# A change to a kernel

A Trainium2 kernel in raw Bass. Each change is traced through the code before it is run; then its result is given, and at the end why.

## The inputs

From the reference program:

~~~python
D_MODEL = 1024
BATCH = 1
SEQ = 512
DEPTH = 2
N_A = DEPTH // 2
N_B = DEPTH - N_A
DIFF_HEADS = 8
DIFF_HEAD_DIM = 64
DIFF_V_DIM = 2 * DIFF_HEAD_DIM
DIFF_QK_WIDTH = DIFF_HEADS * 2 * DIFF_HEAD_DIM
DIFF_V_WIDTH = DIFF_HEADS * DIFF_V_DIM
MLA_HEADS = 8
MLA_NOPE = 128
MLA_ROPE = 64
MLA_V = 128
Q_LORA = 384
KV_LORA = 256
D_FF = 4 * D_MODEL
ROPE_THETA = 10000.0
EPS = 1e-6
SUBLN_EPS = 1e-5
Q_BLOCK = 128
DEPTH_2 = 1
HEAD_DIM = 64
MIX_WIDTH = D_MODEL
GROUP_WIDTH = MIX_WIDTH // 4
CONV_WIDTH = 3
POOL_WINDOWS = (2, 4, 8, 16)
POOL_GROUP = GROUP_WIDTH // len(POOL_WINDOWS)
DSA_HEADS = GROUP_WIDTH // HEAD_DIM
IDX_HEADS = 8
IDX_DIM = 64
DSA_TOPK_MAX = 256
MOBA_HEADS = GROUP_WIDTH // HEAD_DIM
MOBA_BLOCK = 256
MOBA_TOPB_MAX = 3
REL_BUCKETS = 32
REL_MAX_DIST = 128
N_ATTN_HEADS = DSA_HEADS + MOBA_HEADS
D_FF_2 = -(-8 * D_MODEL // (3 * 256)) * 256
PLE_DIM = 256
MOBA_Q_BLOCK = 64
RMS_EPS = 1e-6
IN_COLS = sum(SPLIT_SIZES)
_drawn_inputs = setup_inputs
def setup_inputs(seed=0):
    out = dict(first_inputs(seed))
    for name, value in second_inputs(seed + 1).items():
        if name != "x":
            out[name + "_2"] = value
    return out
def setup_inputs(seed=0):
    import zlib
    import numpy as np
    out = dict(_drawn_inputs(seed))
    spreads = {}
    factors = {'lambda_q2': 8.0,
     'kv_in_norm_g': 7.063,
     'kv_norm_g': 7.062,
     'q_norm_g': 8.0,
     'pool_scale_2': 2.68,
     'g_ple_2': 23.573}
    for name, (base, spread) in spreads.items():
        noise = np.random.default_rng([zlib.crc32(name.encode()), seed]).standard_normal(out[name].shape)
        drawn = base * np.exp(spread * noise) if base else spread * noise
        out[name] = __import__('jax').numpy.asarray(drawn.astype(out[name].dtype))
    for name, factor in factors.items():
        out[name] = (out[name] * factor).astype(out[name].dtype)
    return out
~~~

## The kernel

This version passes the check below. Parts that the changes do not touch are left out, as marked.

~~~python
from contextlib import ExitStack
import numpy as np
import concourse.bass as bass
from concourse import mybir
F32 = mybir.dt.float32
F32R = mybir.dt.float32r
BF16 = mybir.dt.bfloat16
ALU = mybir.AluOpType
ACT = mybir.ActivationFunctionType
AX = mybir.AxisListType
P = 128
S = 512
QT = S // P
# ... lines 14 to 16 left out
HEADS = 8
# ... lines 18 to 27 left out
    at = 0
# ... lines 29 to 53 left out
SSQ = [sum(ADDED[:n]) for n in range(N_NORMS + 1)]
STATS = [n if n < 7 else n - 1 for n in range(N_NORMS)]
QKV_STEPS = range(5, 12)
# ... lines 57 to 62 stand in the diff
    return c is not None and c % 3 != 2
def score_banks(n):
    return 0 if n <= SWAP else 2
# ... lines 66 to 79 left out
QUARTERS = [slice(KD // 4 * 256 * j, KD // 4 * 256 * (j + 1)) for j in range(4)]
FIRST, SECOND = slice(0, KD // 2 * 256), slice(KD // 2 * 256, KD * 256)
# ... lines 82 to 84 left out
POOL_GROUPS = ((0, slice(0, 64), 0, 2), (0, slice(64, 128), 1, 4), (1, slice(0, 64), 2, 8), (1, slice(64, 128), 3, 16))
# ... lines 86 to 89 left out
    pair, par = jb // 2, jb % 2
# ... lines 91 to 109 left out
ROWLEN = P * QT * (QT + 1) // 2
# ... lines 111 to 113 left out
def build(nc, wst, xT, gains, cos, sin, ident_in, mask_in, lam, pT_in, tab_in, buckets_in, pool_w_in, pool_fix_in, outT):
    ctx = ExitStack()
    with ctx:
        def sem(name):
            return ctx.enter_context(nc.semaphore(name))
        base = [(nc.sbuf_base + 31) // 32 * 32]
        top = nc.sbuf_usable_end
        def at(name, shape, dt, offset):
            return nc.alloc_sbuf_tensor_at(name, shape, dt, offset=offset)
# ... lines 123 to 134 left out
        xb_at = base[0]
# ... lines 136 to 158 left out
        negmin = sb("negmin", [P, 2, 8])
        rowsum, rinv = sb("rowsum", [P, 2, 8]), sb("rinv", [P, 2, QT])
        coef2, eps_o = sb("coef2", [P, 2, QT]), sb("eps_o", [P, HEADS, QT])
# ... lines 162 to 172 stand in the diff
        mask_row = at("mask_row", [P, S], F32, G + 64 * K)
        whi.append(at("whi_late", [P, CHUNK], F32R, G + 16 * K))
        wlo.append(at("wlo_late", [P, CHUNK], F32R, G + 24 * K))
# ... lines 176 to 180 left out
        squares0 = at("squares0", [P, KD, S], F32, xb_at + 16 * K)
# ... lines 182 to 186 left out
        cq2, ck2 = (at(n, [P, 2, S], F32, G + (20 + 4 * j) * K) for j, n in enumerate(("cq2", "ck2")))
        cv = at("cv", [P, QT, 256], F32, G + 28 * K)
        dq2, dk2 = (at(n, [P, 2, S], F32, G + (32 + 4 * j) * K) for j, n in enumerate(("dq2", "dk2")))
# ... lines 190 to 243 left out
        ps = [ctx.enter_context(nc.psum_tensor(f"ps{b}", [P, S], F32)) for b in range(8)]
# ... lines 245 to 252 left out
        bank_free = [sem(f"bank_free{b}") for b in range(4)]
# ... lines 254 to 268 left out
        xh_done = sem("xh_done")
# ... lines 270 to 281 left out
        rope_done = sem("rope_done")
        lam_done = sem("lam_done")
        kr_zero = sem("kr_zero")
        lam_exp = sem("lam_exp")
        score_done = sem("score_done")
# ... lines 287 to 292 stand in the diff
        kr_full = sem("kr_full")
        mask_done = sem("mask_done")
        mask_row_done = sem("mask_row_done")
# ... lines 296 to 300 left out
        tr_done = sem("tr_done")
        ptc_done = sem("ptc_done")
        o_done = sem("o_done")
# ... lines 304 to 309 left out
        ot_done = sem("ot_done")
# ... lines 311 to 358 left out
        def _(sp):
# ... lines 360 to 363 left out
            def load_pairs(c0, c1):
                with sp.Fori(0, (c1 - c0) // 2) as i:
                    for s in range(2):
# ... lines 367 to 382 stand in the diff
                sp.dma_start(raw[0][:, QUARTERS[j]], wst[0][:, QUARTERS[j]])\
                    .then_inc(first_full[j] if j < 3 else raw_full[0], 16)
# ... lines 385 to 395 left out
            for dst, src in consts:
                sp.dma_start(dst, src).then_inc(const_loaded, 16)
            for c in range(2, 6):
                load(c, c % 2)
            stage_diff(0)
            stage_diff(1)
            for c in range(6, 9):
                load(c, c % 2)
# ... lines 404 to 411 stand in the diff
            sp.wait_ge(rope_lo, 1)
            for hf in range(2):
                for row in (0, 64):
                    sp.dma_start(mla_kr[row + 32 * hf:row + 32 * hf + 32, :].bitcast(F32), k_eo_hi[0:32, hf, :].bitcast(F32))\
                        .then_inc(kr_full, 16)
                sp.dma_start(mla_kr_lo[32 * hf:32 * hf + 32, :].bitcast(F32), k_eo_lo[0:32, hf, :].bitcast(F32)).then_inc(kr_full, 16)
            sp.wait_ge(rope_lo, 5)
            for n in range(HEADS):
                tile = T["uq"] + 4 + n
                sp.wait_ge(bank_free[tile % 4], tile // 4 + 1)
                par, rows = n % 2, slice(32 * (n % 4), 32 * (n % 4) + 32)
# ... lines 423 to 425 left out
                for hf in range(2):
                    sp.dma_start(mla_qr[par][32 * hf:32 * hf + 32, :].bitcast(F32),
                                 qr_hi[2 * (n // 4) + hf][rows, :].bitcast(F32)).then_inc(mla_full[par], 16)
                    sp.dma_start(mla_qr[par][64 + 32 * hf:96 + 32 * hf, :].bitcast(F32),
                                 qr_lo[rows, 2 * (n // 4) + hf, :].bitcast(F32)).then_inc(mla_full[par], 16)
                if n >= 2:
                    sp.wait_ge(o_done, HEADS + n - 1)
# ... lines 433 to 458 left out
        def _(pe):
# ... lines 460 to 570 left out
            def broadcast(n, src=None):
                if src is None:
                    pe.wait_ge(rstd_t_done, n + 1)
                    src = rstd_t[:, 4 * n:4 * n + 4]
# ... lines 575 to 597 left out
            def mlp(stage, norm, xhi, xlo, hhi, hlo, x0, hid0, rows=False):
                c, t = C[stage], T[stage]
                def one_round(r, first):
                    for u in range(4):
# ... lines 602 to 606 left out
                        features((c + u) % 2, c + u + 8 * r, t + 2 * u, xhi, xlo, per=16, i=r, hook=hook,
                                 fresh=(xh_done, xl_done, x0) if first and u == 0 else None)
# ... lines 609 to 622 left out
            tokens(c % 2, c + 2, T["qkv"] + 4, xa_hi, xa_lo)
            for u in (3, 4):
                features((c + u) % 2, c + u, T["qkv"] + 2 * u, xa_hi, xa_lo)
# ... lines 626 to 632 stand in the diff
                elif (n, i) == (SWAP + 1, 0):
                    for comp in range(2):
                        pe.wait_ge(bank_free[2 + comp], CHUNK_USE[8] + 1)
# ... lines 636 to 646 stand in the diff
                w_hi, w_lo = (w[c % 2][:, :].rearrange("p (k m) -> p k m", k=KD) for w in (whi, wlo))
                b = CHUNK_BANKS[c] + u
                if 0 in halves:
                    pe.wait_ge(bank_free[b], CHUNK_USE[c])
                    if c == SWAP + 6:
                        pe.wait_ge(score_free[u], 4 * (SWAP + 1))
                for half in halves:
                    if is_rope(c):
                        m = slice(u * P, u * P + P)
# ... lines 656 to 658 left out
                    else:
                        q = slice((2 * u + half) * P, (2 * u + half + 1) * P)
# ... lines 661 to 665 left out
            def transposes(src, ready, n, part=range(QT), turned=False, into=PT):
                for j in part:
# ... lines 668 to 677 left out
                    mm.then_inc(tr_done, 1)
            def weighted(src, vals, head, n, taken):
# ... lines 680 to 686 left out
                mm.then_inc(o_done, 1)
# ... lines 688 to 697 left out
            def diff_weighted(n):
                if n % 2 == 0:
                    c = 3 * (n // 2) + 2
                    for u in range(2):
                        pe.wait_ge(bank_free[CHUNK_BANKS[c] + u], CHUNK_USE[c] + 1)
                weighted(pT[n % 2], v_tok, n, n, oc_done)
            def diff_step(n):
                c = head_chunk(n)
                if n == SWAP:
                    diff_scores(n + 1, 0)
                qkv_part(c, 0, (0, 1))
                diff_transposes(n, (0, 1, 2))
                if n != SWAP:
                    diff_scores(n + 1, 0)
                diff_transposes(n, (3,))
                qkv_part(c, 1, (0,))
                diff_scores(n + 1, 1)
# ... lines 715 to 723 stand in the diff
                if ks[0] == 0 and 0 in tiles:
                    if u == 1:
                        pe.wait_ge(wo_half, 1)
# ... lines 727 to 734 left out
                for a in tiles:
                    for k in ks:
                        m = slice(a * P, a * P + P)
# ... lines 738 to 810 left out
            for q in range(QT):
                for half in range(2):
                    tt = t + 8 + 2 * q + half
                    bank_ready(tt)
                    for k in range(2):
                        rows, cols = slice(q * P, q * P + P), slice(512 * half, 512 * half + 512)
# ... lines 817 to 835 left out
            def mla_weighted(par, n):
# ... lines 837 to 843 left out
                mm.then_inc(o_done, 1)
# ... lines 845 to 894 left out
            def index_scores(i):
                for hd in range(IDX_HEADS):
# ... lines 897 to 902 left out
                    rows = slice(64 * (hd % 2), 64 * (hd % 2) + 64)
                    pe.matmul(ps[tt % 4][:, 0:P * (i + 1)], iq[rows, hd // 2, P * i:P * i + P],
                              (ik_iw, ik_odd)[hd % 2][rows, 0:P * (i + 1)], start=True, stop=True).then_inc(tile_done, 1)
            def scores2(pair, tiles):
                jobs = (2 * pair, 2 * pair + 1)
                for i in tiles:
# ... lines 909 to 913 left out
                    for jb in jobs:
                        q, k, _, hd = JOBS[jb]
                        rows = slice(64 * (hd % 2), 64 * (hd % 2) + 64)
# ... lines 917 to 928 left out
            def weighted2(pair):
# ... lines 930 to 941 left out
                mm.then_inc(o_done, 1)
# ... lines 943 to 1030 left out
        def _(act):
            def hi(c0, j, t_before):
# ... lines 1033 to 1036 left out
                act.activation(whi[slot][:, :], raw[slot][:, :], ACT.Copy).then_inc(whi_done, 1)
            def bank_out(t, per=0, i=0):
                act.wait_ge(bank_free[t % 4], t // 4 + 1 + (per // 4) * i)
            def x_hi(dst, src, scale):
                act.activation(dst, src, ACT.Copy, scale=scale).then_inc(xh_done, 1)
# ... lines 1042 to 1060 left out
            act.activation(whi[1][:, FIRST], raw[1][:, FIRST], ACT.Copy).then_inc(first_hi, 1)
            square0(ORDER0[1])
            act.wait_ge(raw_full[1], 16)
            act.activation(whi[1][:, SECOND], raw[1][:, SECOND], ACT.Copy).then_inc(whi_done, 1)
# ... lines 1065 to 1068 left out
            def take_v(c, u):
                b = CHUNK_BANKS[c] + u
                act.wait_ge(tile_done, 2 * c + u + 1)
                for half in range(2):
                    q = 2 * u + half
# ... lines 1074 to 1086 stand in the diff
                    j = 4 * comp + i
                    act.wait_ge(nm_done, 8 * n + 2 * i + comp + 1)
                    if i == 0 and comp == 0 and n >= 2:
                        act.wait_ge(tr_done, 4 * (n - 1))
                    act.activation(probs[par][:, comp, OFF[i]:OFF[i] + P * (i + 1)], ps[banks + comp][:, 0:P * (i + 1)],
                                   ACT.Exp, bias=negmin[:, par, j:j + 1], scale=-1.0,
                                   accum_out=rowsum[:, par, j:j + 1]).then_inc(score_free[comp], 1)
            def copy_pT(pT, par, n, part=range(QT), src=PT):
                for j in part:
                    i = TR_ORDER[j]
                    act.wait_ge(tr_done, 4 * n + TR_BANK[j])
                    if j == 0 and not (isinstance(n, int) and n < 2):
                        act.wait_ge(o_done, n - 1)
                    act.activation(pT[par][:, OFF[i]:OFF[i] + P * (i + 1)], src[i],
                                   ACT.Copy).then_inc(ptc_done, 1)
            def diff_copy_o(par, n):
                act.wait_ge(o_done, n + 1)
                if not (isinstance(n, int) and n < 2):
                    act.wait_ge(ot_done, n - 1)
                act.activation(o_raw[par][:, :, :].rearrange("p a b -> p (a b)"), O_PS[:, :],
                               ACT.Copy).then_inc(oc_done, 1)
# ... lines 1108 to 1110 left out
                act.activation(o_sq[:, :], o_raw[par][:, :, :].rearrange("p a b -> p (a b)"), ACT.Square).then_inc(sqo_done, 1)
            def head_hi(dst, n, n0, scale):
                act.wait_ge(ot_done, n0 + n + 1)
# ... lines 1114 to 1119 stand in the diff
                    hi(c + 1, 0, 2 * c)
                elif n == HEADS - 2:
                    hi(C["wo_a"] + 1, 0, T["wo_a"])
                if n == HEADS - 2:
                    copy_pT(pT, n % 2, n, (0, 1, 2))
                    diff_exp(n + 1, 0)
                    copy_pT(pT, n % 2, n, (3,))
                elif n >= 0:
                    copy_pT(pT, n % 2, n)
                values = c is not None and not is_rope(c)
# ... lines 1130 to 1140 left out
                        take_v(c, 1)
                diff_exp(n + 1, 2)
                if n < 0:
# ... lines 1144 to 1149 stand in the diff
                diff_step(n)
            diff_square(0, HEADS - 2)
            c = C["wo_a"] + 2
            act.wait_ge(raw_full[c % 2], 16 * (c // 2 + 1))
            act.activation(whi[2][:, :], raw[c % 2][:, :], ACT.Copy).then_inc(whi_done, 1)
            copy_pT(pT, 1, HEADS - 1, src=PT_LAST)
# ... lines 1156 to 1159 left out
            def residual(stage, dst, gname, ahead=False):
                c, t = C[stage], T[stage]
                for u in range(4):
                    if u >= 3 * ahead:
                        hi(c + u + 1, 0, t + 2 * u)
                    if ahead and u == 1:
                        hi(c + 3, 0, t + 4)
# ... lines 1167 to 1169 left out
            def mlp(stage, hhi, dst, gname, rows=False):
                c, t = C[stage], T[stage]
                def one_round(r, first, last):
                    for u in range(4):
# ... lines 1174 to 1177 left out
                        if first and u == 2 and rows:
                            act.wait_ge(rows_mm, 1)
                            act.activation(bias_rows[0:HEADS, :], ps[PT0][0:HEADS, 0:ROWS], ACT.Copy).then_inc(rows_done, 1)
# ... lines 1181 to 1212 left out
            act.wait_ge(rope_done, 9)
            act.activation(k_eo_hi[0:32, :, :], k_eo[0:32, :, :], ACT.Copy).then_inc(rope_hi, 1)
# ... lines 1215 to 1229 left out
            for u in range(3):
                hi(c + u + 1, 0, t + 4 * u)
                if u < 2:
                    act.wait_ge(rope_done, 10 + u)
                    for j in (2 * u, 2 * u + 1):
                        act.activation(qr_hi[j][:, :], qr_eo[:, j, :], ACT.Copy).then_inc(rope_hi, 1)
            def mla_exp(par, n, tiles=range(QT)):
                for i in tiles:
                    b = (T["mla"] + i) % 4
                    act.wait_ge(nm_done, NM_DIFF + 4 * n + i + 1)
                    if i == 0 and not (isinstance(n, int) and n < 2):
                        act.wait_ge(tr_done, 4 * (HEADS + n - 1))
# ... lines 1242 to 1244 left out
            def mla_copy_pT(par, n):
                for j, i in enumerate(TR_ORDER):
                    act.wait_ge(tr_done, 4 * (HEADS + n) + TR_BANK[j])
                    if j == 0 and not (isinstance(n, int) and n < 2):
                        act.wait_ge(o_done, HEADS + n - 1)
                    act.activation(mla_pT[par][:, 0:i + 1, P * i:P * i + P],
                                   PT[i].rearrange("p (a b) -> p a b", a=i + 1),
                                   ACT.Copy).then_inc(ptc_done, 1)
            def mla_hi(par, n):
                act.wait_ge(o_done, HEADS + n + 1)
# ... lines 1255 to 1289 left out
            def exp2(pair, tiles):
                for i in tiles:
                    for jb in (2 * pair, 2 * pair + 1):
                        b, buf = T_JOB[jb][i] % 4, probs2[PROBS2[jb]]
                        act.wait_ge(nm_done, NM_MLA + 8 * pair + 2 * i + jb % 2 + 1)
                        if i == 0 and PROBS2_LAST[jb] is not None:
                            act.wait_ge(tr_done, 4 * (2 * HEADS + PROBS2_LAST[jb] + 1))
# ... lines 1297 to 1371 left out
            def half_high(c, half, t_before):
                act.wait_ge(raw_full[c % 2], 16 * (c // 2 + 1))
                act.wait_ge(tile_done, t_before)
                part, made = ((FIRST, half_hi), (SECOND, whi_done))[half]
                act.activation(whi[c % 2][:, part], raw[c % 2][:, part], ACT.Copy).then_inc(made, 1)
            def onto_residual(gname, n0, stage):
                def part(k):
                    done, order = (res_dve, RES_DVE) if k in RES_DVE else (res_pool, RES_POOL)
                    act.wait_ge(done, len(order) * n0 + order.index(k) + 1)
                    x_hi(xb_hi[:, k, :], h[:, k, :], g(gname, k))
# ... lines 1382 to 1402 left out
            def take_rstd(n):
                act.wait_ge(bc_done, n + 1)
                act.activation(rstd_f[:, :], BC[:, :], ACT.Copy).then_inc(rstd_f_done, 1)
            def gate_up(r, n):
                c, t = C[f"gu{r}"], T[f"gu{r}"]
                def pair(i, first=False):
                    for s in range(2):
# ... lines 1410 to 1422 left out
                        act.activation(xa_hi[:, 2 * i + s, :], hid_t[:, s, :], ACT.Copy).then_inc(hid_hi, 1)
# ... lines 1424 to 1463 left out
        def _(dve):
            def lo(c, slot):
                dve.wait_ge(whi_done, c + 1)
                dve.tensor_tensor(wlo[slot][:, :], raw[slot][:, :], whi[slot][:, :].bitcast(F32),
                                  ALU.subtract).then_inc(wlo_done, 1)
            def x_lo(dst, src, scale, dst_hi, n):
                dve.wait_ge(xh_done, n + 1)
                dve.scalar_tensor_tensor(out=dst, in0=src, scalar=scale, in1=dst_hi.bitcast(F32),
                                         op0=ALU.mult, op1=ALU.subtract).then_inc(xl_done, 1)
            def sum_squares(squares, n):
                dve.wait_ge(sq_done, SQ[n] + KD)
                dve.tensor_tensor(squares[:, 0:4, :], squares[:, 0:4, :], squares[:, 4:8, :], ALU.add).then_inc(ssq_done, 1)
                dve.wait_ge(ssq_done, SSQ[n] + 1)
                dve.tensor_tensor(squares[:, 0:2, :], squares[:, 0:2, :], squares[:, 2:4, :], ALU.add).then_inc(ssq_done, 1)
                dve.wait_ge(ssq_done, SSQ[n] + 2)
                dve.tensor_tensor(ssq[:, :], squares[:, 0, :], squares[:, 1, :], ALU.add).then_inc(ssq_done, 1)
            def lo_halves(c, halves=(0, 1), first_hi_part=None):
# ... lines 1481 to 1484 left out
                for half in halves:
                    part, made = ((FIRST, half_lo), (SECOND, wlo_done))[half]
                    dve.tensor_tensor(wlo[c % 2][:, part], raw[c % 2][:, part], whi[c % 2][:, part].bitcast(F32),
                                      ALU.subtract).then_inc(made, 1)
# ... lines 1489 to 1491 left out
            def mean_square(n, dim):
                dve.wait_ge(stat_done, STATS[n] + 1)
                dve.tensor_scalar(ms_t[:, 4 * n:4 * n + 4], STAT[:, 0:QT], 1.0 / dim, EPS, ALU.mult, ALU.add).then_inc(ms_done, 1)
            def take_rstd(n, dst=None):
                dve.wait_ge(bc_done, n + 1)
                dve.tensor_copy((rstd_f if dst is None else dst)[:, :], BC[:, :]).then_inc(rstd_f_done, 1)
# ... lines 1498 to 1503 left out
            def first_parts(slot, part, hi_done, n, made):
                dve.wait_ge(hi_done, n)
                dve.tensor_tensor(wlo[slot][:, part], raw[slot][:, part], whi[slot][:, part].bitcast(F32),
                                  ALU.subtract).then_inc(made, 1)
# ... lines 1508 to 1519 left out
            for j in range(3):
# ... lines 1521 to 1524 left out
                dve.tensor_tensor(squares0[:, 0:2, :], squares0[:, 0:2, :], squares0[:, more:more + 2, :],
                                  ALU.add).then_inc(ssq_done, 1)
            dve.wait_ge(ssq_done, SSQ[0] + 3)
            dve.tensor_tensor(ssq[:, :], squares0[:, 0, :], squares0[:, 1, :], ALU.add).then_inc(ssq_done, 1)
            dve.wait_ge(const_loaded, 16 * len(consts))
            for j in range(2):
                dve.tensor_tensor_reduce(out=lam_in[:, 2 * j, :], in0=lam_in[:, 2 * j, :],
                                         in1=lam_in[:, 2 * j + 1, :], scale=1.0, scalar=0.0, op0=ALU.mult,
                                         op1=ALU.add, accum_out=lam_ab[:, j:j + 1]).then_inc(lam_done, 1)
            dve.wait_ge(lam_exp, 1)
            dve.scalar_tensor_tensor(out=neg_lam[:, :], in0=lam_ab[:, 3:4], scalar=-LAMBDA_INIT, in1=lam_ab[:, 2:3],
                                     op0=ALU.add, op1=ALU.subtract).then_inc(dve_const, 1)
# ... lines 1537 to 1539 left out
            def rope(t, dst1, dst2, cos_n, sin_n, rope_tmp, n_before, per=0, i=0):
                be, bo = ps[t % 4], ps[(t + 1) % 4]
                tile_ready(t + 1, per, i)
                if not (isinstance(n_before, int) and n_before < 1):
                    dve.wait_ge(rope_done, n_before)
# ... lines 1545 to 1549 left out
            lo(2, 0)
            take_rstd(0)
            def tables(cos_n, sin_n, scale, n_before):
                for dst, src in ((cos_n, cos_t), (sin_n, sin_t)):
                    dve.scalar_tensor_tensor(out=dst[:, :], in0=src[:, :], scalar=scale, in1=rstd_f[:, :],
                                             op0=ALU.mult, op1=ALU.mult).then_inc(table_done, 1)
                dve.wait_ge(table_done, n_before + 2)
            tables(cos_r, sin_r, 1.0, 0)
            dve.memset(mask_row[:, 0:S - P], 0.0).then_inc(mask_row_done, 1)
# ... lines 1559 to 1588 stand in the diff
                    b, w = ps[score_banks(n) + comp], P * (i + 1)
                    dve.wait_ge(score_done, 8 * n + 2 * i + comp + 1)
                    dve.tensor_tensor_reduce(out=b[:, 0:w], in0=b[:, 0:w], in1=mask_row[:, S - w:S], scale=-DIFF_SCALE,
                                             scalar=3e38, op0=ALU.add, op1=ALU.min, accum_out=negmin[:, n % 2, j:j + 1])\
                       .then_inc(nm_done, 1)
            def diff_coefs(n):
                par = n % 2
                s1, s2 = rowsum[:, par, 0:QT], rowsum[:, par, QT:2 * QT]
                for comp in range(2):
                    dve.wait_ge(score_free[comp], 4 * n + 4)
# ... lines 1599 to 1605 left out
            def diff_combine(n):
                par = n % 2
                for i in TR_ORDER:
                    w = slice(OFF[i], OFF[i] + P * (i + 1))
                    dve.scalar_tensor_tensor(out=probs[par][:, 0, w], in0=probs[par][:, 1, w],
                                             scalar=coef2[:, par, i:i + 1], in1=probs[par][:, 0, w],
                                             op0=ALU.mult, op1=ALU.add).then_inc(a_done, 1)
            def diff_mean_square(n):
# ... lines 1614 to 1617 left out
                dve.scalar_tensor_tensor(out=o_ms[:, :], in0=o_ss[:, :], scalar=1.0 / P, in1=eps_o[:, n, :],
                                         op0=ALU.mult, op1=ALU.add).then_inc(oms_done, 1)
            def head_lo(dst, dst_hi, n, x0, scale):
                dve.wait_ge(xh_done, x0 + n + 1)
                dve.scalar_tensor_tensor(out=dst[:, n, :], in0=OT[:, :], scalar=scale,
                                         in1=dst_hi[:, n, :].bitcast(F32),
                                         op0=ALU.mult, op1=ALU.subtract).then_inc(xl_done, 1)
            def diff_step(n):
# ... lines 1626 to 1629 left out
                if c is not None:
                    lo(c + 1, (c + 1) % 2)
# ... lines 1632 to 1635 left out
                if is_rope(c):
                    rope_part(c, 0)
                if n < HEADS - 1:
                    for i in range(3):
                        diff_min(n + 1, i)
                if is_rope(c):
# ... lines 1642 to 1647 stand in the diff
                diff_step(n)
            def lo_half(part, done):
                dve.tensor_tensor(wlo[1][:, part], raw[1][:, part], whi[1][:, part].bitcast(F32),
                                  ALU.subtract).then_inc(done, 1)
# ... lines 1652 to 1662 left out
            lo_half(SECOND, wlo_done)
            diff_min(n + 1, 3)
            n = HEADS - 1
# ... lines 1666 to 1672 stand in the diff
            for n in (HEADS - 2, HEADS - 1):
                head_lo(xb_lo, xb_hi, n, X["diff_o"], gsub[:, 0:1])
            def residual(stage, dst, dst_hi, gname, x0, ahead=False, banks=(None,) * KD):
                c, t = C[stage], T[stage]
                for u in range(4):
                    if u >= 3 * ahead:
                        lo(c + u + 1, (c + u + 1) % 2)
                    if ahead and u == 1:
                        lo(c + 3, (c + 3) % 2)
                    for a in range(2):
                        add_residual(2 * u + a, t + 2 * u + a, bank=banks[2 * u + a])
                    for a in range(2):
                        k = 2 * u + a
                        x_lo(dst[:, k, :], h[:, k, :], gname(k), dst_hi[:, k, :], x0 + k)
            def add_residual(k, t, per=0, i=0, bank=None):
                tile_ready(t, per, i)
                dve.tensor_tensor(h[:, k, :], ps[t % 4 if bank is None else bank][:, :], h[:, k, :],
                                  ALU.add).then_inc(bank_free[t % 4], 1)
# ... lines 1691 to 1782 left out
            def mla_min(par, n, tiles):
                for i in tiles:
# ... lines 1785 to 1787 left out
                    dve.tensor_tensor_reduce(out=b[:, 0:w], in0=b[:, 0:w], in1=mask_row[:, S - w:S], scale=1.0, scalar=3e38,
                                             op0=ALU.add, op1=ALU.min, accum_out=negmin[:, par, i:i + 1]).then_inc(nm_done, 1)
# ... lines 1790 to 1823 left out
            dve.tensor_scalar(ms_t[:, 24:28], pairs[:, :, 0], 1.0 / D, EPS, ALU.mult, ALU.add).then_inc(ms_done, 1)
# ... lines 1825 to 1851 left out
            def index_sum(i):
                row = idx_score[:, IDX_OFF[i]:IDX_OFF[i] + P * (i + 1)]
                for hd in range(IDX_HEADS):
                    j, tt = IDX_HEADS * (i - 1) + hd, T_IDX[i] + hd
                    src = idx_relu[:, j % 2, 0:P * (i + 1)]
# ... lines 1857 to 1914 left out
            def pool_mean(j):
                a, rows, src, w = POOL_GROUPS[j]
# ... lines 1917 to 2000 left out
            def onto_residual(n, gname, gnext, x0, n0, c_next):
                for k in (KD - 2, KD - 1):
                    dve.wait_ge(sq_done, SQ[n] + k + 1)
                    dve.wait_ge(ssq_done, SSQ[n] + k - 1)
                    dve.tensor_tensor(ssq[:, :], ssq[:, :], squares2[:, k, :], ALU.add).then_inc(ssq_done, 1)
# ... lines 2006 to 2009 left out
                def add(k):
                    dve.wait_ge(branch_done, KD * n0 + k + 1)
                    dve.tensor_tensor(h[:, k, :], h[:, k, :], branch[:, k, :], ALU.add).then_inc(res_dve, 1)
# ... lines 2013 to 2080 left out
            def add_gated(k):
                dve.wait_ge(gated_done, k + 1)
                dve.tensor_tensor(h[:, k, :], h[:, k, :], projected[:, k, :], ALU.add).then_inc(y_done, 1)
# ... lines 2084 to 2111 left out
            for j, half in enumerate(HALVES):
# ... lines 2113 to 2120 left out
                dve.tensor_tensor(h[:, k, half], h[:, k, half], projected[:, k, half], ALU.add).then_inc(y_done, 1)
        @block.gpsimd
        def _(pool):
            def square_tile(src, k, n):
                if k == 0:
                    pool.tensor_tensor(ssq[:, :], src, src, ALU.mult).then_inc(sq_done, 1)
                else:
                    if k >= 2:
                        pool.wait_ge(ssq_done, SSQ[n] + k - 1)
                    pool.tensor_tensor(sq_tmp[:, :], src, src, ALU.mult).then_inc(sq_done, 1)
                    pool.wait_ge(sq_done, SQ[n] + k + 1)
                    pool.tensor_tensor(ssq[:, :], ssq[:, :], sq_tmp[:, :], ALU.add).then_inc(ssq_done, 1)
# ... lines 2133 to 2135 left out
            def add_squares(squares, n, last=KD):
                for k in range(1, last):
# ... lines 2138 to 2140 left out
                    pool.tensor_tensor(ssq[:, :], squares[:, 0, :] if k == 1 else ssq[:, :], squares[:, k, :],
                                       ALU.add).then_inc(ssq_done, 1)
# ... lines 2143 to 2145 left out
            def rope(t, dst1, dst2, rope_tmp, per=0, i=0):
                b = (t + 1) % 4
                pool.wait_ge(bank_free[b], (t + 1) // 4 + 1 + (per // 4) * i)
# ... lines 2149 to 2158 stand in the diff
                pool.wait_ge(oc_done, n + 1)
                if square:
# ... lines 2161 to 2169 left out
            for n in range(HEADS - 1):
                if n >= 1:
                    diff_norm((n - 1) % 2, n - 1)
                if is_rope(head_chunk(n)):
# ... lines 2174 to 2210 left out
            for k in range(1, KD):
# ... lines 2212 to 2214 left out
                for sums, src in ((ssq, squares), (sq_tmp, squares_g)):
                    pool.tensor_tensor(sums[:, :], src[:, 0, :] if k == 1 else sums[:, :], src[:, k, :],
                                       ALU.add).then_inc(ssq_done, 1)
            rstd(6)
            rstd(7)
            for c in range(*POOL_LO):
# ... lines 2221 to 2223 left out
                pool.tensor_tensor(wlo[c % 2][:, :], raw[c % 2][:, :], whi[c % 2][:, :].bitcast(F32),
                                   ALU.subtract).then_inc(wlo_done, 1)
            def window(dst, src, shift, low):
                pool.tensor_tensor(dst[:, low:PAD + S], src[:, low:PAD + S], src[:, low - shift:PAD + S - shift],
                                   ALU.add).then_inc(pool_s_done, 1)
# ... lines 2229 to 2234 left out
            for a, windows in ((0, ((0, 1, 1), (1, 2, 3))), (1, ((2, 1, 1), (3, 2, 3), (2, 4, 7), (3, 8, 15)))):
                tt = T_PROJ[4 + a]
                pool.wait_ge(bank_free[tt % 4], tt // 4 + 1)
                src = pool_v[:, a, :]
                for dst, shift, low in windows:
# ... lines 2240 to 2242 left out
                    src = pool_s[dst]
# ... lines 2244 to 2249 left out
            def onto_residual(n0, n):
                for k in RES_POOL:
                    pool.wait_ge(branch_done, KD * n0 + k + 1)
                    pool.tensor_tensor(h[:, k, :], h[:, k, :], branch[:, k, :], ALU.add).then_inc(res_pool, 1)
# ... lines 2254 to 2256 left out
            def gate_up(r, n):
                t = T[f"gu{r}"]
                def pair(i):
                    for s in range(2):
# ... lines 2261 to 2268 left out
                        pool.tensor_tensor(xa_lo[:, 2 * i + s, :], hid_t[:, s, :],
                                           xa_hi[:, 2 * i + s, :].bitcast(F32), ALU.subtract).then_inc(hid_lo, 1)
# ... lines 2271 to 2296 left out
        for part in range(2):
# ... lines 2298 to 2309 left out
    for part in range(2):
# ... lines 2311 to 2313 left out
    for part in range(2):
# ... lines 2315 to 2318 left out
    at = dict(a_in=0, a_c=256, a_b=512, pv=768, cq=1024, ck=1280, cv=1536, iq=1792, ik=2304, iw=2368, dq=2376, dk=2632, dv=2888)
# ... lines 2320 to 2362 left out
    for a, rows, _, w in POOL_GROUPS:
        out[rows, a, :] = w / np.minimum(np.arange(PAD) + 1, w)
    return out.reshape(P, -1)
def pool_blocks(w):
    out = np.zeros((P, 2, P), w.dtype)
    for j in range(4):
        rows = slice(64 * (j % 2), 64 * (j % 2) + 64)
# ... lines 2370 to 2392 left out
~~~

## The check

Each version is built for the chip and then run in the instruction-level simulator with its race detector on. The run must end, and the outputs must be finite and agree with the reference within bounds. A version can fail by a data race, a semaphore race, a deadlock, NaN or inf, wrong values, a read of memory that it has not written, or a refusal by the build. The simulator fills memory that was never written with NaN and refuses most reads of bytes that still belong to an earlier tile.

## Change 1, to the kernel above

~~~diff
--- before.py
+++ after.py
@@ -57,6 +57,8 @@
 CHUNK_BANKS = (0, 2, 0, 2, 0, 2, 2, 2, 2, 0, 0, 0)
 CHUNK_USE = [CHUNK_BANKS[:c].count(CHUNK_BANKS[c]) for c in range(12)]
 SWAP = QKV_STEPS[CHUNK_BANKS[5:].index(0)] - 6
+QK_HI, QK_LO = (0, 4, 4, 8), (8, 12, 8, 12)
+STAGED = 16 * 12
 def head_chunk(n):
     return 6 + n if 6 + n in QKV_STEPS else None
 def is_rope(c):
@@ -162,11 +164,12 @@
         o_ss, o_ms, o_rstd = (sb(n, [P, QT]) for n in ("o_ss", "o_ms", "o_rstd"))
         G = base[0]
         K = 1024
-        qk_raw = [at(f"qk_raw{j}", [P, 2, 2, S], F32, xb_at + (16 + 8 * j) * K) for j in range(2)]
+        qk = at("qk", [P, 16, S], F32, xb_at)
         v_tok = at("v_tok", [P, QT, D], F32, G)
-        stage = [at(f"stage{s}", [P, 2, S], F32, G + (16 + 4 * s) * K) for s in range(2)]
+        stage = [at(f"stage{s}", [P, 4, S], F32R, G + o * K) for s, o in enumerate((16, 44))]
+        stage_lo = [at(f"stage_lo{s}", [P, S], F32R, G + o * K) for s, o in enumerate((62, 52))]
         probs = [at(f"probs{s}", [P, 2, ROWLEN], F32, G + (24 + 10 * s) * K) for s in range(2)]
-        pT = [at(f"pT{s}", [P, ROWLEN], F32, G + (44 + 5 * s) * K) for s in range(2)]
+        pT = [at(f"pT{s}", [P, ROWLEN], F32, G + (29 + 10 * s) * K) for s in range(2)]
         o_raw = [at(f"o_raw{s}", [P, QT, P], F32, G + (54 + 2 * s) * K) for s in range(2)]
         cos_r, sin_r = (at(n, [P, S], F32, G + (58 + 2 * j) * K) for j, n in enumerate(("cos_r", "sin_r")))
         rope_even, rope_odd = at("rope_even", [P, S], F32, rstd_at), at("rope_odd", [P, S], F32, sq_at + 2 * K)
@@ -287,6 +290,9 @@
         score_free = [sem(f"score_free{c}") for c in range(2)]
         rope_hi = sem("rope_hi")
         stage_full = [sem(f"stage_full{s}") for s in range(2)]
+        rope_odd_done = sem("rope_odd_done")
+        qk_hi_done = sem("qk_hi_done")
+        qk_lo_done = sem("qk_lo_done")
         mla_full = [sem(f"mla_full{s}") for s in range(2)]
         v_full = [sem(f"v_full{s}") for s in range(2)]
         rope_lo = sem("rope_lo")
@@ -367,16 +373,36 @@
                         load(c0 + s + 2 * i, (c0 + s) % 2)
                 if (c1 - c0) % 2:
                     load(c1 - 1, (c1 - 1) % 2)
-            def stage_diff(n):
+            def stage_diff(n, what="qk"):
                 pair, par = n // 2, n % 2
-                sp.wait_ge(rope_done, 2 * pair + 2)
-                if pair:
+                hi, lo = QK_HI[pair], QK_LO[pair]
+                def part(slots, comp, own, hf, src):
+                    rows = 64 * (comp if own else 1 - comp) + 32 * hf
+                    from_rows = slice(32 * (2 * par + comp), 32 * (2 * par + comp) + 32)
+                    dst = stage_lo[par][rows:rows + 32, :] if slots is None else stage[par][rows:rows + 32, slots, :]
+                    sp.dma_start(dst.bitcast(F32), qk[from_rows, src, :]).then_inc(stage_full[par], 16)
+                if pair and "q" in what:
                     sp.wait_ge(score_done, 8 * (n - 1))
-                for comp in range(2):
-                    for hf in range(2):
-                        rows = slice(32 * (2 * par + comp), 32 * (2 * par + comp) + 32)
-                        sp.dma_start(stage[par][64 * comp + 32 * hf:64 * comp + 32 * hf + 32, :, :],
-                                     qk_raw[pair % 2][rows, hf, :, :]).then_inc(stage_full[par], 16)
+                if what != "k":
+                    sp.wait_ge(qk_lo_done, 2 * pair + len(what))
+                else:
+                    sp.wait_ge(qk_hi_done, 2 * pair + 2)
+                for own in (True, False):
+                    if what == "k" and not own:
+                        sp.wait_ge(qk_lo_done, 2 * pair + 2)
+                    for comp in range(2):
+                        for hf in range(2):
+                            q, k = hi + 2 * hf, (hi if own else lo) + 2 * hf + 1
+                            if what == "qk":
+                                part(slice(2 * comp, 2 * comp + 2), comp, own, hf, slice(q, k + 1, k - q))
+                            elif what == "q":
+                                part(2 * comp, comp, own, hf, q)
+                            else:
+                                part(2 * comp + 1, comp, own, hf, k)
+                if "q" in what:
+                    for comp in range(2):
+                        for hf in range(2):
+                            part(None, comp, True, hf, lo + 2 * hf)
             def load_x(i):
                 sp.dma_start(h[:, 2 * i:2 * i + 2, :], x_view[:, 2 * i:2 * i + 2, :]).then_inc(x_loaded[i], 16)
             def load_quarter(j):
@@ -404,8 +430,9 @@
             for n in range(2, 6):
                 stage_diff(n)
                 load(n + 7, (n + 7) % 2)
+            stage_diff(6, "q")
             load(13, 1)
-            stage_diff(6)
+            stage_diff(6, "k")
             stage_diff(7)
             load_pairs(14, C["dkv"] + 2)
             load_pairs(C["dkv"] + 2, C["wo_b"] + 2)
@@ -626,7 +653,7 @@
             def diff_scores(n, i):
                 banks = score_banks(n)
                 if i == 0:
-                    pe.wait_ge(stage_full[n % 2], 64 * (n // 2 + 1))
+                    pe.wait_ge(stage_full[n % 2], STAGED * (n // 2 + 1) + (16 * 8 if n == 6 else 0))
                 if (n, i) == (0, 0):
                     for comp in range(2):
                         pe.wait_ge(bank_free[comp], CHUNK_USE[4] + 1)
@@ -636,11 +663,14 @@
                 else:
                     for comp in range(2):
                         pe.wait_ge(score_free[comp], 4 * n + i)
-                q = slice(P * i, P * i + P)
+                q, w = slice(P * i, P * i + P), max(P * (i + 1), 2 * P)
+                st = stage[n % 2]
+                for comp in range(2):
+                    pe.matmul(ps[banks + comp][:, 0:w], st[:, 2 * comp, q], st[:, 2 * comp + 1, 0:w], start=True, stop=False)
                 for comp in range(2):
                     rows = slice(64 * comp, 64 * comp + 64)
-                    pe.matmul(ps[banks + comp][:, 0:P * (i + 1)], stage[n % 2][rows, 0, q],
-                              stage[n % 2][rows, 1, 0:P * (i + 1)], start=True, stop=True).then_inc(score_done, 1)
+                    pe.matmul(ps[banks + comp][:, 0:w], stage_lo[n % 2][rows, q], st[rows, 2 * comp + 1, 0:w],
+                              start=False, stop=True).then_inc(score_done, 1)
             def qkv_part(c, u, halves):
                 if u == 0 and 0 in halves:
                     pe.wait_ge(wlo_done, c + 1)
@@ -715,9 +745,9 @@
                 qkv_part(c, 1, (1,))
                 diff_scores(n + 1, 2)
                 diff_weighted(n)
-                diff_scores(n + 1, 3)
                 if n >= 1:
                     turn(o_raw[(n - 1) % 2], n - 1, X["diff_o"] + n - 1)
+                diff_scores(n + 1, 3)
             def out_part(u, ks, tiles=(0, 1)):
                 c, t, slot = C["wo_a"] + u, T["wo_a"] + 2 * u, (0, 1, 2)[u]
                 w_hi, w_lo = (w[slot][:, :].rearrange("p (k m) -> p k m", k=KD) for w in (whi, wlo))
@@ -1074,13 +1104,25 @@
                     ins = act.activation(v_tok[:, q, 256 * (c // 3):256 * (c // 3) + 256],
                                          ps[b][:, 256 * half:256 * half + 256], ACT.Copy, scale=rstd_t[:, q:q + 1])
                 ins.then_inc(bank_free[b], 1)
+            def qk_high(pair, s):
+                act.wait_ge(rope_done, 2 * pair + s + 1)
+                act.wait_ge(rope_odd_done, 2 * pair + s + 1)
+                if pair >= 2:
+                    for par in range(2):
+                        act.wait_ge(stage_full[par], STAGED * pair)
+                both = lambda at0: slice(at0 + s, at0 + s + 3, 2)
+                act.activation(qk[:, both(QK_HI[pair]), :].bitcast(F32R), qk[:, both(QK_LO[pair]), :], ACT.Copy).then_inc(qk_hi_done, 1)
             hi(2, 0, 2)
             hi(3, 0, 4)
             act.wait_ge(rstd_t_done, 1)
             for u in range(2):
                 take_v(2, u)
             hi(4, 0, 6)
+            for s in range(2):
+                qk_high(0, s)
             hi(5, 0, 8)
+            for s in range(2):
+                qk_high(1, s)
             def diff_exp(n, i):
                 par, banks = n % 2, score_banks(n)
                 for comp in range(2):
@@ -1114,6 +1156,8 @@
                 act.activation(dst[:, n, :], OT[:, :], ACT.Copy, scale=scale).then_inc(xh_done, 1)
             def diff_step(n):
                 c = head_chunk(n)
+                if n == HEADS - 2:
+                    act.wait_ge(stage_full[1], STAGED * 4)
                 if n >= 2:
                     head_hi(xb_hi, n - 2, 0, gsub[:, 0:1])
                 if c is not None:
@@ -1144,6 +1188,8 @@
                     take_v(c, 1)
                 else:
                     diff_copy_o(n % 2, n)
+                if n >= 0 and is_rope(c):
+                    qk_high(c // 3, c % 3)
                 diff_exp(n + 1, 3)
             act.wait_ge(dve_const, 4)
             for n in range(-1, HEADS - 1):
@@ -1559,30 +1605,42 @@
             dve.tensor_scalar(mask_row[:, S - P:S], mask[:, :], -1.0, None, ALU.mult).then_inc(mask_row_done, 1)
             def rope_part(c, u):
                 pair, s = c // 3, c % 3
-                b, raw_qk = CHUNK_BANKS[c] + u, qk_raw[pair % 2]
+                b, x0, x1 = CHUNK_BANKS[c] + u, QK_LO[pair] + s, QK_LO[pair] + 2 + s
                 if u == 0:
                     if 2 * pair + s:
                         dve.wait_ge(rope_done, 2 * pair + s)
+                        dve.wait_ge(rope_odd_done, 2 * pair + s)
                     if pair >= 2 and s == 0:
                         for par in range(2):
-                            dve.wait_ge(stage_full[par], 64 * (pair - 1))
+                            dve.wait_ge(stage_full[par], STAGED * (pair - 1))
                 tile_ready(2 * c + u)
                 if u == 0:
-                    dve.tensor_tensor(raw_qk[:, 0, s, :], ps[b][:, :], cos_r[:, :], ALU.mult)
+                    dve.tensor_tensor(qk[:, x0, :], ps[b][:, :], cos_r[:, :], ALU.mult)
                     dve.tensor_tensor(rope_odd[:, :], ps[b][:, :], sin_r[:, :], ALU.mult).then_inc(bank_free[b], 1)
                 else:
                     dve.tensor_tensor(rope_even[:, :], ps[b][:, :], sin_r[:, :], ALU.mult)
-                    dve.tensor_tensor(raw_qk[:, 1, s, :], ps[b][:, :], cos_r[:, :], ALU.mult).then_inc(bank_free[b], 1)
+                    dve.tensor_tensor(qk[:, x1, :], ps[b][:, :], cos_r[:, :], ALU.mult).then_inc(bank_free[b], 1)
+                    for j in range(2):
+                        dve.wait_ge(bank_free[CHUNK_BANKS[c] + j], CHUNK_USE[c] + 1)
+                    dve.tensor_tensor(qk[:, x1, :], qk[:, x1, :], rope_odd[:, :], ALU.add).then_inc(rope_odd_done, 1)
+            def qk_low(pair, s):
+                dve.wait_ge(qk_hi_done, 2 * pair + s + 1)
+                both = lambda at0: slice(at0 + s, at0 + s + 3, 2)
+                dve.tensor_tensor(qk[:, both(QK_LO[pair]), :].bitcast(F32R), qk[:, both(QK_LO[pair]), :], qk[:, both(QK_HI[pair]), :],
+                                  ALU.subtract).then_inc(qk_lo_done, 1)
             for c in (0, 1):
                 for u in range(2):
                     rope_part(c, u)
             lo(3, 1)
             lo(4, 0)
+            for s in range(2):
+                qk_low(0, s)
             for u in range(2):
                 rope_part(3, u)
             lo(5, 1)
             for u in range(2):
                 rope_part(4, u)
+            qk_low(1, 0)
             def diff_min(n, i):
                 for comp in range(2):
                     j = 4 * comp + i
@@ -1642,6 +1700,10 @@
                     rope_part(c, 1)
                 if n < HEADS - 1:
                     diff_min(n + 1, 3)
+                if n < 0:
+                    qk_low(1, 1)
+                elif is_rope(c):
+                    qk_low(c // 3, c % 3)
             dve.wait_ge(dve_const, 4)
             dve.wait_ge(mask_row_done, 2)
             for n in range(-1, HEADS - 2):
@@ -1666,7 +1728,7 @@
             diff_coefs(n)
             diff_combine(n)
             diff_mean_square(n - 1)
-            dve.wait_ge(tr_done, 4 * n)
+            dve.wait_ge(o_done, n)
             dve.wait_ge(whi_done, C["wo_a"] + 3)
             dve.tensor_tensor(wlo[2][:, :], raw[0][:, :], whi[2][:, :].bitcast(F32), ALU.subtract).then_inc(wlo_done, 1)
             diff_mean_square(n)
@@ -2149,10 +2211,9 @@
                 pool.tensor_tensor(dst1, dst1, rope_tmp[:, 0, :], ALU.subtract)
                 pool.tensor_tensor(dst2, dst2, rope_tmp[:, 1, :], ALU.add).then_inc(rope_done, 1)
             def rope_add(c):
-                raw_qk, s, b = qk_raw[c // 3 % 2], c % 3, CHUNK_BANKS[c] + 1
+                b, x0 = CHUNK_BANKS[c] + 1, QK_LO[c // 3] + c % 3
                 pool.wait_ge(bank_free[b], CHUNK_USE[c] + 1)
-                pool.tensor_tensor(raw_qk[:, 0, s, :], raw_qk[:, 0, s, :], rope_even[:, :], ALU.subtract)
-                pool.tensor_tensor(raw_qk[:, 1, s, :], raw_qk[:, 1, s, :], rope_odd[:, :], ALU.add).then_inc(rope_done, 1)
+                pool.tensor_tensor(qk[:, x0, :], qk[:, x0, :], rope_even[:, :], ALU.subtract).then_inc(rope_done, 1)
             for c in (0, 1, 3, 4):
                 rope_add(c)
             def diff_norm(par, n, square=True):
~~~

### Trace

1. The hunks, in order.
 - Constants QK_HI, QK_LO and STAGED = 192.
 - Buffers: `qk` of 16 slots at `xb_at`; F32R `stage` (8 KiB) at G+16K and G+44K; `stage_lo` (2 KiB) at G+62K and G+52K; `pT` moved to G+29K and G+39K.
 - Three new semaphores.
 - SP: `stage_diff` rewritten, head 6 split into "q" and "k".
 - PE: new `stage_full` threshold, scores as two accumulating F32R matmuls per component, `turn` ahead of `diff_scores(n + 1, 3)`.
 - ACT: `qk_high`, and a guard at n == 6.
 - DVE: `rope_part` on `qk`, the odd add, `qk_low`, and `o_done` instead of `tr_done` before `wlo[2]`.
 - Pool: only the even subtract remains in `rope_add`.

2. Layout in bytes over G: v_tok 0–16K, stage0 16–24K, probs0 24–34K (ROWLEN = 1280 words, 5 KiB per component), probs1 34–44K, stage1 44–52K, stage_lo1 52–54K, o_raw 54–58K, cos_r/sin_r 58–62K, stage_lo0 62–64K, mask_row from 64K. These do not collide, except that pT0 (29–34K) is exactly `probs0[:,1,:]` and pT1 is `probs1[:,1,:]`. That alias needs testing.

3. Can `copy_pT(n)` overwrite component 1 before `diff_combine` reads it? Tile i of pT shares its OFF[i] range with tile i of component 1. The copy waits `tr_done`, the transposes take combine's output of that tile, and that same combine instruction read component 1. Ordered, tile by tile.

4. Can `diff_exp(n+1)` overwrite pT while `weighted(n-1)` reads it? Its own `tr_done` wait does not cover that read. But ACT executed `diff_copy_o(n-1)` with `act.wait_ge(o_done, n)` in step n-1, ahead of step n. For head 2, written in step 1, `o_done >= 1` was met in step 0; for head 7, `o_done >= 6` in step 5. The in-order ACT queue closes it.

5. `wlo_late` covers G+24–32K, hence part of pT0. DVE now waits `o_done >= 7`, so weighted(6) is complete; probs0's transposes precede that. `whi_late` covers stage0, whose last reader is scores(6,3), already consumed by ACT's exps of head 6. Both hold.

6. Counts. "qk" issues 8 + 4 = 12 DMAs, 192. "q" issues 12 and "k" 8. Parity 0: 3·192 + 320 = 896, and PE waits 192·4 + 128 = 896 for n = 6. Parity 1: 768, as PE and the ACT guard wait. Could a later head's DMAs fill an earlier threshold? Staging n waits `score_done >= 8(n-1)`, so head n-2 was scored and its full count had arrived. No ambiguous fill.

7. Values. Slot is base + 2·hf + s. Rope: x0 = ps·cos, minus rope_even; x1 = ps·cos, plus rope_odd. For pair 0, hf = 0: own slice(0,2,1) gives slots 0,1; other slice(0,10,9) gives 0 and 9. Pair 3 other: slice(8,14,5) gives 8 and 13. So the 128-row matmul yields qhi·khi + qhi·klo, and the 64-row one adds qlo·khi from own rows. Three terms, the proper split. `both` tops out at slice(13,16,2), in range. The wide w = 256 at i = 0 adds columns that the min, masked to 128, never reads; K columns 0–255 are staged.

8. PSUM: both components' `start=True` go to different banks, and each closes with its own `stop=True`. `score_free` or `bank_free` is awaited for both components beforehand. The 64-row matmuls of the two components sit in different row tiles but write different banks, which the Trainium skill's PSUM page allows. `score_done` rides on the closing matmul.

9. Same-engine RAW in `rope_part`: the odd add needs rope_odd (second product of u = 0) and x1 (last product of u = 1). Each carries a `bank_free` increment and the add waits both at CHUNK_USE + 1. The next trip waits `rope_done` and `rope_odd_done` before overwriting the temporaries. Pool's `rope_add` waits the u = 1 increment, which follows x0's product on DVE. Closed.

10. Slot reuse. Pair 2 low (8–11) over pair 0 low: DVE waits 192. Pair 3 low (12–15): waits 384. Pair 2 high (4–7) over pair 1 high: ACT waits 384. Pair 3 high (8–11) over pair 2 low: waits 576. `qk_low` waits `qk_hi_done`, which itself followed both rope adds. Staging waits 2·pair+2, or 7 for head 6's q. Complete.

11. `head_hi` and `head_lo` write the xb region during steps 2–6, and the xb_hi/xb_lo offsets are left out. Pair 0 is staged before step 2 (384 in step 0), pair 2 before step 4 (576 in step 3), and the guard in step 6 covers head 7 before k = 4. That pattern fits slots 2k, 2k+1 per k, but the offsets are not printed.

12. Deadlock: ACT step 0 sits in `qk_high(2,0)` for heads 2 and 3 staged. Head 3 needs `score_done >= 16`, including scores(1,3); PE needs `score_free >= 7`, from exp(1,2), earlier on ACT. SP's load(9) in between depends on chunk 7, handled at the start of step 0. Step 3 wants head 5 staged: score 32, PE step 2. The step 6 guard wants score 48, PE step 4; load(13)'s slot is released by chunk 11's lo in DVE step 4. No cycle.

13. Moved `turn(n-1)` now gates scores(n+1,3). It depends on Pool's norm of n-1; Pool does that before `rope_add`, and the shown DVE tail puts its mean square after combine. `diff_copy_o(n)` needs only `ot_done >= n-1`, met in step n-1. ACT's `qk_high` needs Pool past norm, not scores(n+1,3). Some norm lines are left out; the printed ones form no loop.

14. Legality: F32R outputs are written by ACT and DVE through bitcast, DMA moves them as F32, as mla_kr does; no cast and no PSUM operand on Pool. Every partition of `stage` is filled (own and other rows), as is `stage_lo`.

15. No fault follows from the printed lines. The riskiest new access is exp into component 1 over pT, closed by `act.wait_ge(o_done, n + 1)` in `diff_copy_o`; the residual risk is the unprinted xb offsets. The forecast is a pass.

Verdict before the run: it passes the check (chance of passing: 82 in 100).

### Result

The version passed the check. It also gave the right result on a Trainium2 chip.

## Why change 1 passed

A near version failed with a data race:

~~~text
RaceCondition: Single-core race (core 0)
WRITE(xb_58) without proper synchronization with prior op READ(qk_91) that updates stage_full1 to 592, but this WRITE only waited on stage_full1 >= 576. The prior op is SDMA packets on HWDGE queue of SP (qSPDynamicHW) engines 0,1,2,3,4,5,6,7,8,9,10,11,12,13,14,15 (#122 on engine 0).
Prior Instruction I-343 :  SP DMACopy wait:S[qk_lo_done]>=8 out=[dt.float32@stage1_94_set:[[2048, 32], [1, 1024]]] in=[dt.float32@qk_91_set+528384:[[8192, 32], [1, 1024]]] queue=qSPDynamicHW mode=Copy oob_is_err=True cce_op=AluOpType.bypass single_packet=False ant_dge_precooked=False  update:S[stage_full1]+=16
[cut]
~~~

From that version to this one:

~~~diff
--- before.py
+++ after.py
@@ -1157,4 +1157,6 @@
             def diff_step(n):
                 c = head_chunk(n)
+                if n == HEADS - 2:
+                    act.wait_ge(stage_full[1], STAGED * 4)
                 if n >= 2:
                     head_hi(xb_hi, n - 2, 0, gsub[:, 0:1])
~~~

The place most easily broken is the region that `qk` and the next stage's `xb` share. `qk` starts at `xb_at`, and `head_hi(xb_hi, n - 2, ...)` writes into it while later heads are still being staged by DMA.

The near version's message pins one pair. The read offset 528384 is 64·8192 + 4096, so partition 64, slot 8, and 1024 elements are slots 8 and 9. Partition 64 is head 7 (par 1, comp 0), and `S[qk_lo_done]>=8` is pair 3. This is head 7's first staging DMA, taking `stage_full1` from 576 to 592. The write to `xb_58` had waited only for 576.

The message does not name the writer. It is likely ACT's `head_hi` for head 4 at step 6: the only added lines precede it, and 576 is what ACT's `qk_high(3, ...)` waits for, `STAGED * pair` with pair 3.

The added `act.wait_ge(stage_full[1], STAGED * 4)` raises that to 768, all of head 7's 12 DMAs. Head 6's reads are already covered: ACT ran its exps in step 5, behind scores that PE held for 896.

The rule, from the message and the skill's DMA page: a partial semaphore count does not show a DMA has finished with its bytes; the full count does.

The trace in hindsight. The forecast was right. Step 11 decided it: it named the overwrite of `qk` by the heads' outputs and the step 6 guard, which the near run confirms. Step 15 ranked the pT alias as riskiest, while the near version's fault lay in step 11's place. Step 11 rested on unprinted xb offsets; its pattern of slots 2k, 2k+1 agrees with the message, where the read covers slots 8 and 9, k = 4. Steps 3 and 13 also rested partly on left-out lines. The pass settles for the simulator, and the right chip output supports, that the unprinted offsets and the moved `turn` do no harm here.

To carry over. When a staging buffer is laid over the next stage's output, list for each early output write which slots are still being read by DMAs, and check that the writing engine has waited, itself or through another engine's wait, for the full count of the last such DMA, not the count of the previous round.
